# A change to a kernel

A Trainium2 kernel in raw Bass. Each change is traced through the code before it is run; then its result is given, and at the end why.

## The inputs

From the reference program:

~~~python
D_MODEL = 1024
BATCH = 1
SEQ = 128
DEPTH = 1
DEC_BATCH = 1
DEC_SEQ = 1024
PAST_LEN = 128
GRID_W = 64
H_A = 8
N_A = 64
D_A = H_A * N_A
H_B = 8
N_B = 64
D_B = H_B * N_B
LORA_W = 64
LORA_A = 64
LORA_G = 128
D_A_COLS = 3 * D_A + LORA_W + LORA_A + LORA_G
D_IN = D_A_COLS + 3 * D_B
WIN_R = 8
WIN_C = 16
N_EXPERTS = 16
EC_FACTOR = 2
D_EXPERT = 2816
RMS_EPS = 1e-6
GN_EPS = 64e-5
ATTN_SCALE = N_B ** -0.5
NEG_INF = -1e30
kernel_name = 'hybrid_rwkv7_natten_ec_diffusion_step'
_drawn_inputs = setup_inputs
def setup_inputs(seed: int = 0) -> dict:
    key = jax.random.key(seed)
    ks = jax.random.split(key, 40)
    nrm = lambda i, shape, s: jax.random.normal(ks[i], shape, jnp.float32) * s
    return {
        'x_prompt': nrm(0, (BATCH, SEQ, D_MODEL), 1.0),
        'x_sample': nrm(1, (DEC_BATCH, DEC_SEQ, D_MODEL), 1.0),
        'cache_na_k': nrm(2, (DEC_BATCH, DEPTH, PAST_LEN, H_B, N_B), 1.0),
        'cache_na_v': nrm(3, (DEC_BATCH, DEPTH, PAST_LEN, H_B, N_B), 1.0),
        'state_rwkv': nrm(4, (DEC_BATCH, DEPTH, 2, H_A, N_A, N_A), 0.5),
        'c': nrm(5, (DEC_BATCH, D_MODEL), 1.0),
        'c_ctx': nrm(6, (D_MODEL,), 1.0),
        'final_norm_g': 1.0 + nrm(7, (D_MODEL,), 0.05),
        'norm1_g': 1.0 + nrm(8, (DEPTH, D_MODEL), 0.05),
        'norm2_g': 1.0 + nrm(9, (DEPTH, D_MODEL), 0.05),
        'w_mod': nrm(10, (DEPTH, D_MODEL, 6 * D_MODEL), D_MODEL ** -0.5),
        'b_mod': nrm(11, (DEPTH, 6 * D_MODEL), 0.01),
        'w_in': nrm(12, (DEPTH, D_MODEL, D_IN), D_MODEL ** -0.5),
        'mu_prev': jax.random.uniform(ks[13], (DEPTH, D_A_COLS), jnp.float32, 0.0, 0.5),
        'mu_next': jax.random.uniform(ks[14], (DEPTH, D_A_COLS), jnp.float32, 0.0, 0.5),
        'w0': nrm(15, (DEPTH, 2, D_A), 0.5),
        'w_up': nrm(16, (DEPTH, 2, LORA_W, D_A), LORA_W ** -0.5),
        'a0': nrm(17, (DEPTH, 2, D_A), 0.5),
        'a_up': nrm(18, (DEPTH, 2, LORA_A, D_A), LORA_A ** -0.5),
        'g_up': nrm(19, (DEPTH, LORA_G, D_A), LORA_G ** -0.5),
        'k_k': 0.85 + nrm(20, (DEPTH, D_A), 0.05),
        'k_a': 1.0 + nrm(21, (DEPTH, D_A), 0.05),
        'r_k': nrm(22, (DEPTH, H_A, N_A), 0.1),
        'gn_g': 1.0 + nrm(23, (DEPTH, D_A), 0.05),
        'gn_b': nrm(24, (DEPTH, D_A), 0.01),
        'rpb': nrm(25, (DEPTH, H_B, 2 * WIN_R - 1, 2 * WIN_C - 1), 0.1),
        'w_out': nrm(26, (DEPTH, D_MODEL, D_MODEL), D_MODEL ** -0.5),
        'router': nrm(27, (DEPTH, D_MODEL, N_EXPERTS), D_MODEL ** -0.5),
        'e_gate': nrm(28, (DEPTH, N_EXPERTS, D_MODEL, D_EXPERT), D_MODEL ** -0.5),
        'e_up': nrm(29, (DEPTH, N_EXPERTS, D_MODEL, D_EXPERT), D_MODEL ** -0.5),
        'e_down': nrm(30, (DEPTH, N_EXPERTS, D_EXPERT, D_MODEL), D_EXPERT ** -0.5),
    }
def setup_inputs(seed=0):
    import zlib
    import numpy as np
    out = dict(_drawn_inputs(seed))
    spreads = {}
    factors = {'state_rwkv': 6.437, 'b_mod': 2.846, 'gn_g': 2.879, 'gn_b': 23.551, 'rpb': 3.77}
    for name, (base, spread) in spreads.items():
        noise = np.random.default_rng([zlib.crc32(name.encode()), seed]).standard_normal(out[name].shape)
        drawn = base * np.exp(spread * noise) if base else spread * noise
        out[name] = __import__('jax').numpy.asarray(drawn.astype(out[name].dtype))
    for name, factor in factors.items():
        out[name] = (out[name] * factor).astype(out[name].dtype)
    return out
~~~

## The kernel

This version passes the check below. Parts that the changes do not touch are left out, as marked.

~~~python
from contextlib import ExitStack
import concourse.bass as bass
from concourse import mybir
F32 = mybir.dt.float32
BF16 = mybir.dt.bfloat16
I32 = mybir.dt.int32
U32 = mybir.dt.uint32
ALU = mybir.AluOpType
ACT = mybir.ActivationFunctionType
AX = mybir.AxisListType
P = 128
D = 1024
KD = D // P
NS = 1024
NP = 128
NT = NS + NP
TILES = NT // P
CH = 64
CHUNKS = NT // CH
HEADS = 8
HN = 64
DA = HEADS * HN
PAIRS = HEADS // 2
# ... lines 24 to 38 left out
DECAY = 0.6065306597126334
PIECES = [(0, 512), (512, 512), (1024, 128)]
# ... lines 41 to 46 stand in the diff
        self.passed = nc.alloc_semaphore("passed")
        self.bank = [ctx.enter_context(nc.psum_tensor(f"bank{i}", [P, 512], F32)) for i in range(8)]
    def sb(self, name, shape, dt=F32, ctx=None):
        return (ctx or self.ctx).enter_context(self.nc.sbuf_tensor(name, shape, dt))
    def sem(self, name):
        self.sems.append(self.nc.alloc_semaphore(name))
        return self.sems[-1]
# ... lines 54 to 62 left out
    def __init__(self, eng, sem, chip=None):
        self.eng, self.sem, self.base, self.count, self.chip = eng, sem, 0, 0, chip
# ... lines 65 to 79 left out
def head(K, A):
    nc = K.nc
    GC = 2048
    GROUPS = 6 * D // GC
    WB = 8
    TW = 32
    CT = GC // 512
    ctx = ExitStack()
    with ctx:
        def sb(name, shape, dt=F32):
            return K.sb("h_" + name, shape, dt, ctx=ctx)
        def sem(name):
            return K.sem("h_" + name)
        vrows = sb("vrows", [V_ROWS, P])
        bias = sb("bias", [P, GROUPS, 512])
# ... lines 95 to 100 left out
        low = sb("low", [P, 2, P])
# ... lines 102 to 109 stand in the diff
        w_in = [sem(f"w_in{i}") for i in range(WB)]
# ... lines 111 to 114 left out
        slab, mm_ok, mod_ok, mt_ps, s1_ok, out_ok = (sem(n) for n in ("slab_used", "mod_mm", "mod_ok", "modT_psum",
# ... lines 116 to 121 stand in the diff
                wv = A["w_mod"].rearrange("l (k p) n -> p (l k) n", p=P)
                def slabs(first, last):
                    for n in range(first, last):
                        if n >= WB:
                            sp.wait_ge(slab, n - WB + 1)
                        g, k = divmod(n, KD)
                        sp.dma_start(wbuf[n % WB][:, :], wv[:, k, g * GC:(g + 1) * GC]).then_inc(w_in[n % WB], 16)
# ... lines 129 to 133 left out
                for j in range(CT):
# ... lines 135 to 141 stand in the diff
                        part, k = 2 * g + j // 2, 4 * (j % 2)
                        sp.dma_start(bass.AP(tensor=K.dram["mod_rows"].tensor, offset=part * 2 * D + k * 2 * P,
# ... lines 144 to 149 stand in the diff
                for col, value in ((0, EPS), (1, KK_EPS), (2, GN_EPS)):
                    pool.memset(K.eps[:, col:col + 1], value)
# ... lines 152 to 154 left out
                pool.memset(bias[:, :, :], 0.0).then_inc(bias_0, 1)
# ... lines 156 to 174 left out
            def _(act):
# ... lines 176 to 191 left out
                for i in range(TILES):
# ... lines 193 to 195 left out
                    nc.scalar.activation(K.hT[:, 4:8, i * P:(i + 1) * P],
                                         bank[1 + 2 * (i % 3)][:, :].rearrange("p (k t) -> p k t", t=P),
                                         ACT.Copy).then_inc(a_ok, 1)
                act.wait_ge(s1_ok, 1)
# ... lines 200 to 207 stand in the diff
                link = Link(dve, v_chain)
                link(V.memset(cond[:, :, :], 0.0))
                dve.wait_ge(v_t, 1)
                V.tensor_copy(K.vecT[:, :], bank[6][:, 0:V_ROWS]).then_inc(vec_ok, 1)
# ... lines 212 to 225 left out
                def biased(g):
                    dve.wait_ge(mm_ok, g + 1)
                    V.tensor_tensor(mod[:, g, :], bank[6 + g % 2][:, :], bias[:, g, :], ALU.add).then_inc(mod_ok, 1)
# ... lines 229 to 242 left out
                V.tensor_tensor(K.s1[:, :, :], K.s1[:, :, :], g, ALU.mult).then_inc(s1_ok, 1)
                dve.wait_ge(s1_ok, 1)
# ... lines 245 to 252 stand in the diff
                for h in range(2):
# ... lines 254 to 256 left out
                for lev in range(6):
                    link(V.tensor_scalar(cmp[:, :], xorf[:, :], float(2 ** (lev + 1)), None, ALU.is_lt))
                    link(V.scalar_tensor_tensor(cmp[:, :], xorf[:, :], float(2 ** lev), cmp[:, :], ALU.is_ge, ALU.mult))
                    for d in range(2):
                        for h in range(2):
                            hs = slice(h * CH, (h + 1) * CH)
# ... lines 263 to 270 stand in the diff
                pe.wait_ge(rows_in, 16 * 14)
# ... lines 272 to 284 left out
                for g in range(GROUPS):
                    if g == 2:
                        pe.wait_ge(mod_ok, 1)
                    for k in range(KD):
                        n = g * KD + k
                        pe.wait_ge(w_in[n % WB], 16 * (n // WB + 1))
                        for j in range(CT):
                            last = nc.tensor.matmul(bank[6 + g % 2][TW * j:TW * (j + 1), :], cond[:, k, :],
# ... lines 293 to 298 stand in the diff
                        pe.wait_ge(mod_ok, 1)
# ... lines 300 to 303 left out
                        pe.wait_ge(s1_ok, 1)
# ... lines 305 to 318 stand in the diff
            return K.sb("r_" + name, shape, dt, ctx=ctx)
# ... lines 320 to 336 stand in the diff
        Q, R = [QR[d][:, 0, :] for d in range(2)], [QR[d][:, 1, :] for d in range(2)]
        B, KB = ([sb(f"{n}{d}", [P, NT]) for d in range(2)] for n in "BK")
# ... lines 339 to 349 left out
        Z, U, S, SK, ST = (sb(n, [P, 2, HN]) for n in ("Z", "U", "S", "SK", "ST"))
        HS = [slice(h * HN, (h + 1) * HN) for h in range(2)]
        bank = K.bank
        def sem(name):
            return K.sem("r_" + name)
        w_in = [sem(f"w_in{i}") for i in range(2)]
        up_in, st_in = sem("up_in"), sem("state_in")
        prow_ok, rpb_in, spread_ok = sem("prow_ok"), sem("rpb_in"), sem("spread_ok")
        rawd = sem("raw_copied")
        shifted = sem("shifted")
        lora_ok = sem("lora_ok")
        v_chain = sem("dve_chain")
        piece_ok, sel_in, sel_ok = sem("piece_projected"), sem("selT_in"), sem("selT_ok")
# ... lines 363 to 369 left out
        var_ps, root_ok, prep_ok, pair_ok = sem("var_psum"), sem("root_ok"), sem("prep_ok"), sem("pair_ok")
# ... lines 371 to 385 left out
        w_in_v = A["w_in"].rearrange("l (k p) n -> p (l k) n", p=P)
# ... lines 387 to 393 left out
# ... lines 394 to 434 stand in the diff
                            sp.dma_start(wblk[i][:, :, :], w_in_v[:, :, c:c + P]).then_inc(w_in[i], 16)
                    sp.wait_ge(st_out, p + 1)
                    for d in range(2):
                        sp.dma_start(A["new_s"][0, 0, d, 2 * p:2 * p + 2, :, :]
# ... lines 439 to 446 stand in the diff
                    for c in pieces:
                        at, n = PIECES[c]
                        for kc in chunks:
                            last = nc.tensor.matmul(bank[first + c][:, 0:n], wblk[buf][:, kc, :],
                                                    K.hT[:, kc, at:at + n], start=(kc == 0), stop=(kc == KD - 1))
                        if KD - 1 in chunks:
                            last.then_inc(piece_ok, 1)
# ... lines 454 to 468 left out
                def heads_back(first):
                    for j in range(3):
                        rows = slice(32 * j, 32 * (j + 1))
# ... lines 472 to 483 stand in the diff
                        for hs in HS:
                            last = nc.tensor.matmul(bank[6][hs, d * HN:(d + 1) * HN], S[hs, d, :], K.idc[hs, :],
# ... lines 486 to 501 left out
                for p in range(PAIRS):
# ... lines 503 to 511 stand in the diff
                    project(0, 3, pieces=[0], chunks=range(4, KD))
                    project(0, 3, pieces=[1])
                    if p:
# ... lines 515 to 524 stand in the diff
                    pe.wait_ge(ag_ok, p * 2 + 1)
                    gates(1, slice(0, HN)).then_inc(wg_ps, 1)
# ... lines 527 to 540 stand in the diff
                        for hs in HS:
                            last = nc.tensor.matmul(bank[6][hs, d * HN:(d + 1) * HN], ST[hs, d, :], K.idc[hs, :],
                                                    start=True, stop=True)
                    last.then_inc(st_t, 1)
# ... lines 545 to 551 stand in the diff
                            at = piece(d, 2 * g + i)
                            for q, src in enumerate((B[d], KB[d])):
# ... lines 554 to 659 left out
                    def state_S(j):
# ... lines 661 to 674 left out
# ... lines 675 to 681 stand in the diff
# ... lines 682 to 721 left out
                        if g < GR:
                            level_Y(g, 4)
                            PV_KV(g)
# ... lines 725 to 732 stand in the diff
                    for c, (at, m) in enumerate(PIECES):
                        dst = at + SAMPLE if at < NS else PROMPT
                        last = nc.scalar.activation(raw[:, dst:dst + m], bank[first + c][:, 0:m], ACT.Copy)
                    last.then_inc(rawd, 1)
                def full(out, first, func, **kw):
                    for c, (at, m) in enumerate(PIECES):
                        last = nc.scalar.activation(out[:, at:at + m], bank[first + c][:, 0:m], func, **kw)
# ... lines 740 to 754 stand in the diff
                    return last
                def finish(p):
# ... lines 757 to 759 left out
                    nc.scalar.activation(rs[0:96, :], bank[0][0:96, 0:THIRD], ACT.Sqrt, bias=K.eps[0:96, 2:3],
                                         scale=1.0 / HN).then_inc(root_ok, 1)
                for p in range(PAIRS):
                    pv, pc = pv2[p % 2], pc2[p % 2]
                    def block_piece(i, c):
# ... lines 765 to 772 stand in the diff
                        if c == 2:
                            last.then_inc(rawd, 1)
                    def decays(d):
# ... lines 776 to 780 left out
                        nc.scalar.activation(e12[:, d, :], mid[:, d, 1, :], ACT.Exp,
                                             scale=-DECAY).then_inc(exps_ok, 1)
                    if p:
                        finish(p - 1)
# ... lines 785 to 790 stand in the diff
                    gates(aa, bias=pv[:, 8:9]).then_inc(ag_ok, 1)
                    act.wait_ge(pair_ok, p + 1)
                    act.wait_ge(ag_ok, p * 2 + 1)
# ... lines 794 to 800 stand in the diff
                      .then_inc(nroot_ok, 1)
                    act.wait_ge(wg_ps, p * 2 + 2)
                    gates(sig, bias=pv[:, 7:8]).then_inc(wg_ok, 1)
# ... lines 804 to 871 left out
            def _(pool):
                pool.memset(prow[:, :], 0.0).then_inc(prow_ok, 1)
# ... lines 874 to 880 stand in the diff
                    pool.wait_ge(aff_ok, p * 2 + 2)
                    nc.gpsimd.tensor_tensor(kds[:, :], kds[:, :], aa[:, :], ALU.add).then_inc(kds_ok, 1)
            @block.vector
# ... lines 884 to 894 stand in the diff
                    link(last)
                def neighbours(out, mp, mn):
                    for s, at, n in SEGS:
                        last = V.scalar_tensor_tensor(out[:, at:at + n], raw[:, s - 1:s - 1 + n], mp,
                                                      out[:, at:at + n], ALU.mult, ALU.add)
                    link(last)
                    for s, at, n in SEGS:
# ... lines 902 to 915 stand in the diff
                                       [:, :, p:p + 1].rearrange("p v q -> p (v q)")))
# ... lines 917 to 922 stand in the diff
                    V.tensor_copy(ST[:, :, :].rearrange("p d n -> p (d n)"), bank[6][:, 0:P]).then_inc(st_out, 1)
                    dve.wait_ge(o_ok, p * STEPS + STEPS)
                    V.tensor_tensor(t0[:, :], t0[:, :], t1[:, :], ALU.add).then_inc(y_sum, 1)
# ... lines 926 to 957 left out
                def cumulated(p, d):
# ... lines 959 to 972 left out
                    if d:
                        V.tensor_tensor(t0[:, :], t1[:, :], sig[:, :], ALU.add).then_inc(exps_in, 1)
                    else:
# ... lines 976 to 988 stand in the diff
# ... lines 989 to 991 left out
# ... lines 992 to 998 stand in the diff
# ... lines 999 to 1009 left out
# ... lines 1010 to 1016 stand in the diff
# ... lines 1017 to 1136 left out
def attention(K, A):
    nc = K.nc
    ctx = ExitStack()
# ... lines 1140 to 1153 left out
    with ctx:
        def sb(name, shape, dt=F32):
            return K.sb("t_" + name, shape, dt, ctx=ctx)
        def sem(name):
            return K.sem("t_" + name)
        wblk = K.wblk + [sb("wq", [P, KD, P])]
# ... lines 1160 to 1172 left out
        bank = K.bank
        w_in = [sem(f"w_in{i}") for i in range(3)]
        ck_in, cv_in, tab_in = sem("ckeys_in"), [sem(f"cvals_in{i}") for i in range(2)], [sem(f"tab_in{i}") for i in range(2)]
        tab_ok = sem("tab_ok")
        proj, t_ps, t_ok = sem("proj"), sem("tok_psum"), sem("tok_ok")
# ... lines 1178 to 1182 left out
        o_ps, o_ok, wo_in = sem("O_psum"), sem("O_ok"), sem("wo_in")
# ... lines 1184 to 1190 stand in the diff
            return p * per + i
        with nc.Block() as block:
# ... lines 1193 to 1267 left out
            def _(pe):
# ... lines 1269 to 1288 left out
                def token_major(p, u):
                    out = turn_bank(p, u)
                    if u == 5:
                        pe.wait_ge(k_ok, count(p, 3, 3))
                        if p == 0:
                            pe.wait_ge(t_ok, 2)
                        nc.tensor.transpose(out[:, 0:P], k[p % 2][:, NS:NT], K.ident[:, :]).then_inc(t_ps, 1)
                        return
                    pe.wait_ge(v_ok, count(p, 3, u + 1))
                    if p == 0 and u == 2:
                        pe.wait_ge(t_ok, 1)
                    for i, t in enumerate(range(4 * u, min(4 * u + 4, TILES))):
                        last = nc.tensor.transpose(out[:, i * P:(i + 1) * P], v[:, t * P:(t + 1) * P], K.ident[:, :])
                    if u == 2:
                        pe.wait_ge(ck_in, 16 * (p + 1))
                        last = nc.tensor.transpose(out[:, P:2 * P], ckrow[:, :], K.ident[:, :])
                    last.then_inc(t_ps, 1)
# ... lines 1306 to 1353 left out
                def weighted(U):
# ... lines 1355 to 1364 left out
                    for j, (at, n, vals, b) in enumerate(todo):
                        for h, hs in enumerate(HS):
# ... lines 1367 to 1376 stand in the diff
# ... lines 1377 to 1392 left out
            def _(act):
                def keys(p, c):
                    at, m = PIECES[c]
                    act.wait_ge(proj, count(p, 9, 4 + c))
                    nc.scalar.activation(k[p % 2][:, at:at + m], piece_bank(p, 3 + c)[:, 0:m], ACT.Copy).then_inc(k_ok, 1)
                def token_major(p, u):
                    act.wait_ge(t_ps, count(p, 4, TURNS.index(u) + 1))
                    src = turn_bank(p, u)
                    if u < 2:
                        nc.scalar.activation(vtok[p % 2][:, 4 * u:4 * u + 4, :].rearrange("p a b -> p (a b)"), src[:, :],
                                             ACT.Copy).then_inc(t_ok, 1)
                    elif u == 2:
                        nc.scalar.activation(vtok[p % 2][:, TILES - 1, :], src[:, 0:P], ACT.Copy)
                        nc.scalar.activation(ck[p % 2][:, :], src[:, P:2 * P], ACT.Copy).then_inc(t_ok, 1)
                    else:
                        if p:
                            act.wait_ge(kv_st, 32 * p)
                        nc.scalar.activation(kout[:, :], src[:, 0:P], ACT.Copy).then_inc(t_ok, 1)
# ... lines 1411 to 1425 left out
                def normalised(U, h):
                    i, n = 2 * (U % NU) + h, width(U)
                    act.wait_ge(r_ok, 2 * U + h + 1)
                    nc.scalar.activation(pr[U % 2][h][:, 0:n], pr[U % 2][h][:, 0:n], ACT.Copy,
                                         scale=st[:, 2, i:i + 1]).then_inc(n_ok, 1)
                def heads_out(U):
# ... lines 1432 to 1443 stand in the diff
                for h in range(2):
# ... lines 1445 to 1534 left out
def mod_row(K, part, s, n=P):
# ... lines 1536 to 1538 left out
    ctx = ExitStack()
    with ctx:
        def sb(name, shape, dt=F32):
            return K.sb("o_" + name, shape, dt, ctx=ctx)
        def sem(name):
            return K.sem("o_" + name)
# ... lines 1545 to 1550 left out
        junk = sb("junk", [P, D])
# ... lines 1552 to 1554 left out
        bank = K.bank
# ... lines 1556 to 1712 left out
    ctx = ExitStack()
# ... lines 1714 to 1757 left out
def experts(K, A):
    nc = K.nc
    ctx = ExitStack()
    DUO = 2
    ND = FB // DUO
    DEPTH = 6
# ... lines 1764 to 1766 left out
        def sb(name, shape, dt=F32):
            return K.sb("e_" + name, shape, dt, ctx=ctx)
        def sem(name):
            return K.sem("e_" + name)
# ... lines 1771 to 1784 left out
        bank = K.bank
        w_in = [sem(f"w_in{i}") for i in range(DEPTH)]
# ... lines 1787 to 2097 left out
                def scaled(e, j):
                    n = slice(j * 512, (j + 1) * 512)
                    dve.wait_ge(y_ps, 2 * e + j + 1)
                    if e and j == 0:
                        dve.wait_ge(sc, 16 * e)
                    V.scalar_tensor_tensor(ye[:, n], bank[3 + j][:, :], K.gate[:, e:e + 1], gt2[:, n], ALU.mult,
                                           ALU.mult).then_inc(s_ok, 1)
# ... lines 2105 to 2188 left out
def trunk(nc, A):
    ctx = ExitStack()
    with ctx:
        K = Chip(nc, ctx)
# ... lines 2193 to 2196 left out
        K.ident = K.sb("ident", [P, P])
        K.eps = K.sb("eps", [P, 3])
        K.vecT = K.sb("vecT", [P, V_ROWS])
        K.modT = K.sb("modT", [P, 16, 2])
        K.s1 = K.sb("s1", [P, KD, 2])
        K.affT = K.sb("affT", [NE, NT])
        K.idx = K.sb("idx", [P, NE], U32)
        K.idxp = K.sb("idxp", [CAPP, NE], U32)
        K.gate = K.sb("gate", [P, NE])
        K.gatep = K.sb("gatep", [CAPP, NE])
        K.idxq = K.sb("idxq", [P, 2], U32)
        K.gateq = K.sb("gateq", [P, 2])
        mixed = ExitStack()
        with mixed:
# ... lines 2211 to 2213 left out
            K.yA = K.sb("yA", [P, PAIRS, NT], ctx=mixed)
            K.wblk = [K.sb(f"wblk{i}", [P, KD, P], ctx=mixed) for i in range(2)]
            scan = ExitStack()
            with scan:
                K.head_ones = K.sb("head_ones", [P, P], ctx=scan)
                K.idc = K.sb("idc", [P, CH], ctx=scan)
# ... lines 2220 to 2225 stand in the diff
                K.next_stage()
# ... lines 2227 to 2240 left out
def kernel(**inputs):
# ... lines 2242 to 2245 left out
    arrays, A = {}, {}
    for name in _INS:
        a = np.ascontiguousarray(inputs[name])
        arrays["in_" + name] = a
        A[name] = nc.dram_tensor("in_" + name, a.shape, mybir.dt.from_np(a.dtype), kind="ExternalInput").ap()
    for name, shape in _OUTS:
        A[name] = nc.dram_tensor("out_" + name, shape, F32, kind="ExternalOutput").ap()
# ... lines 2253 to 2255 left out
~~~

## The check

Each version is built for the chip and then run in the instruction-level simulator with its race detector on. The run must end, and the outputs must be finite and agree with the reference within bounds. A version can fail by a data race, a semaphore race, a deadlock, NaN or inf, wrong values, a read of memory that it has not written, or a refusal by the build. The simulator fills memory that was never written with NaN and refuses most reads of bytes that still belong to an earlier tile.

## Change 1, to the kernel above

~~~diff
--- before.py
+++ after.py
@@ -41,6 +41,9 @@
 V_MUP, V_MUN, V_W0, V_A0, V_KK, V_KA, V_RK, V_GG, V_GB = 0, 12, 24, 32, 40, 44, 48, 52, 56
 V_MUPL, V_MUNL, V_C, V_G1, V_ROWS = 60, 62, 64, 80, 88
 SH1, SC1, GT1, SH2, SC2, GT2 = range(6)
+RAW_WIDTH, SAMPLE, PROMPT = NT + 3, 1, NS + 2
+SEGS = ((SAMPLE, 0, NS), (PROMPT, NS, NP))
+BLK = 3 * PAIRS
 class Chip:
     def __init__(self, nc, ctx):
         self.nc, self.ctx, self.dram, self.sems = nc, ctx, {}, []
@@ -102,8 +105,8 @@
         tri = sb("tri", [P, 2, 2, P], BF16)
         cmp = sb("cmp", [P, P])
         xt = [sb(f"x{i}", [P, D]) for i in range(TILES)]
-        xn = [sb(f"xn{i}", [P, D]) for i in range(2)]
-        junk = [sb(f"junk{i}", [P, D]) for i in range(2)]
+        spare = K.yA[:, :, :].rearrange("p a b -> p (a b)")
+        xn, junk = ([spare[:, (2 * j + i) * D:(2 * j + i + 1) * D] for i in range(2)] for j in range(2))
         ss = sb("ss", [P, 4, TILES])
         bank = K.bank
         rows_in, bias_in, bias_0 = sem("rows_in"), sem("bias_in"), sem("bias_zeroed")
@@ -116,6 +119,11 @@
                                                                       "scales_ok", "rows_stored"))
         sq_ok, ms_ok, rt_ok, rc_ok, xn_ok = (sem(n) for n in ("sumsq", "meansq", "root", "recip", "xn_ok"))
         t_ok, d_ok, a_ok = sem("transposed"), sem("dve_half"), sem("act_half")
+        hd_ok, ha_ok = sem("h_scaled_dve"), sem("h_scaled_act")
+        wl_in, up_in, wk_in = [sem(f"low_rank_in{i}") for i in range(2)], sem("up_in"), sem("keys_in")
+        low_ps, raw_ok, zero_ok, shift_ok, tanh_ok = (sem(n) for n in ("low_rank_psum", "low_rank_raw", "raw_zeroed",
+                                                                       "low_rank_shifted", "tanh_ok"))
+        KORDER = [k // 2 + 4 * (k % 2) for k in range(KD)]
         with nc.Block() as block:
             @block.sync
             def _(sp):
@@ -135,7 +143,18 @@
                     sp.dma_start(bias[TW * j:TW * j + 2, :, :],
                                  bass.AP(tensor=A["b_mod"].tensor, offset=j * 512, ap=[[0, 2], [GC, GROUPS], [1, 512]]))\
                       .then_inc(bias_in, 16)
-                slabs(KD, GROUPS * KD)
+                w_in_v = A["w_in"].rearrange("l (k p) n -> p (l k) n", p=P)
+                for i in range(2):
+                    c = (BLK + i) * P
+                    sp.dma_start(K.wblk[i][:, :, :], w_in_v[:, :, c:c + P]).then_inc(wl_in[i], 16)
+                for d in range(2):
+                    sp.dma_start(K.wup[d][0:HN, :], A["w_up"][0, d, :, 0:P]).then_inc(up_in, 16)
+                    sp.dma_start(K.wup[d][HN:P, :], A["a_up"][0, d, :, 0:P]).then_inc(up_in, 16)
+                sp.dma_start(K.gup[:, :], A["g_up"][0, :, 0:P]).then_inc(up_in, 16)
+                slabs(KD, GROUPS * KD - 2)
+                sp.wait_ge(low_ps, 1)
+                sp.dma_start(K.wblk[0][:, :, :], w_in_v[:, :, DA:DA + P]).then_inc(wk_in, 16)
+                slabs(GROUPS * KD - 2, GROUPS * KD)
                 for g in range(GROUPS):
                     sp.wait_ge(mod_ok, g + 1)
                     for j in range(CT):
@@ -144,6 +163,8 @@
                                              ap=[[P, 2], [2 * P, 4], [1, P]]),
                                      mod[TW * j:TW * j + 2, g, :].rearrange("s (k p) -> s k p", p=P)).then_inc(out_ok, 16)
                 sp.wait_ge(out_ok, 16 * GROUPS * CT)
+                sp.wait_ge(up_in, 16 * 5)
+                sp.wait_ge(wk_in, 16)
             @block.gpsimd
             def _(pool):
                 link = Link(pool, g_chain)
@@ -200,8 +221,17 @@
                 act.wait_ge(a_ok, TILES)
                 for k in range(4, 8):
                     for s, at, n in ((0, 0, NS), (1, NS, NP)):
-                        nc.scalar.activation(K.hT[:, k, at:at + n], K.hT[:, k, at:at + n], ACT.Identity,
-                                             scale=K.s1[:, k, s:s + 1], bias=K.modT[:, SH1 * 8 + k, s:s + 1])
+                        last = nc.scalar.activation(K.hT[:, k, at:at + n], K.hT[:, k, at:at + n], ACT.Identity,
+                                                    scale=K.s1[:, k, s:s + 1], bias=K.modT[:, SH1 * 8 + k, s:s + 1])
+                    last.then_inc(ha_ok, 1)
+                act.wait_ge(zero_ok, 1)
+                act.wait_ge(low_ps, 1)
+                for c, (at, m) in enumerate(PIECES):
+                    to = at + SAMPLE if at < NS else PROMPT
+                    last = nc.scalar.activation(K.raw[:, to:to + m], bank[c][:, 0:m], ACT.Copy)
+                last.then_inc(raw_ok, 1)
+                act.wait_ge(shift_ok, 1)
+                nc.scalar.activation(K.lora[0:HN, :], K.lora[0:HN, :], ACT.Tanh).then_inc(tanh_ok, 1)
             @block.vector
             def _(dve):
                 V = nc.vector
@@ -245,8 +275,9 @@
                 dve.wait_ge(d_ok, TILES)
                 for k in range(4):
                     for s, at, n in ((0, 0, NS), (1, NS, NP)):
-                        V.tensor_scalar(K.hT[:, k, at:at + n], K.hT[:, k, at:at + n], K.s1[:, k, s:s + 1],
-                                        K.modT[:, SH1 * 8 + k, s:s + 1], ALU.mult, ALU.add)
+                        last = V.tensor_scalar(K.hT[:, k, at:at + n], K.hT[:, k, at:at + n], K.s1[:, k, s:s + 1],
+                                               K.modT[:, SH1 * 8 + k, s:s + 1], ALU.mult, ALU.add)
+                    last.then_inc(hd_ok, 1)
                 dve.wait_ge(consts, 1)
                 link(V.tensor_tensor(xori[:, :], rowi[:, :], coli[:, :], ALU.bitwise_xor))
                 link(V.tensor_copy(xorf[:, :], xori[:, :]))
@@ -263,8 +294,21 @@
                             last = V.scalar_tensor_tensor(K.level[hs, d, lev, :], cmp[hs, hs], -1.0, low[hs, d, hs],
                                                           ALU.mult, ALU.mult)
                     link(last)
-                    if lev == 3:
-                        biased(1)
+                V.memset(K.raw[:, :], 0.0).then_inc(zero_ok, 1)
+                link(V.tensor_tensor(K.lc[:, :], K.vecT[:, V_MUPL:V_MUPL + 2], K.vecT[:, V_MUNL:V_MUNL + 2], ALU.add))
+                link(V.tensor_scalar(K.lc[:, :], K.lc[:, :], -1.0, 1.0, ALU.mult, ALU.add))
+                biased(1)
+                dve.wait_ge(raw_ok, 1)
+                for s, at, n in SEGS:
+                    last = V.tensor_scalar(K.lora[:, at:at + n], K.raw[:, s:s + n], K.lc[:, 0:1], None, ALU.mult)
+                link(last)
+                for way, col in ((-1, V_MUPL), (1, V_MUNL)):
+                    for s, at, n in SEGS:
+                        last = V.scalar_tensor_tensor(K.lora[:, at:at + n], K.raw[:, s + way:s + way + n],
+                                                      K.vecT[:, col:col + 1], K.lora[:, at:at + n], ALU.mult, ALU.add)
+                    if way < 0:
+                        link(last)
+                last.then_inc(shift_ok, 1)
                 biased(2)
             @block.tensor
             def _(pe):
@@ -293,6 +337,17 @@
                                                     wbuf[n % WB][:, j * 512:(j + 1) * 512],
                                                     start=(k == 0), stop=(k == KD - 1))
                         last.then_inc(slab, 1)
+                        if g:
+                            kc = KORDER[k]
+                            if k == 0:
+                                pe.wait_ge(wl_in[g - 1], 16)
+                            if g == 1:
+                                pe.wait_ge(hd_ok if kc < 4 else ha_ok, kc % 4 + 1)
+                            for c, (at, n) in enumerate(PIECES):
+                                last = nc.tensor.matmul(bank[3 * (g - 1) + c][:, 0:n], K.wblk[g - 1][:, kc, :],
+                                                        K.hT[:, kc, at:at + n], start=(k == 0), stop=(k == KD - 1))
+                            if k == KD - 1:
+                                last.then_inc(low_ps, 1)
                     pe.wait_ge(slab, (g + 1) * KD)
                     pe.sem_inc(mm_ok, 1)
                     if g == 0:
@@ -305,14 +360,11 @@
 def rwkv(K, A):
     nc = K.nc
     ctx = ExitStack()
-    PW = NT + 3
-    SAMPLE, PROMPT = 1, NS + 2
     LV = 5
     GR = TILES
     STEPS = 2 * GR
     LAST = 2 * (GR - 1) - 1
     ORDER = (1, 0, 2)
-    BLK = 3 * PAIRS
     THIRD, DUP = NT // 3, 16
     with ctx:
         def sb(name, shape, dt=F32):
@@ -320,17 +372,13 @@
         HD, TABW = HEADS * (2 * WR - 1), P
         wblk = K.wblk
         prow = sb("prow", [HD, TABW])
-        lora = sb("lora", [P, NT])
+        lora, raw, wup, gup = K.lora, K.raw, K.wup, K.gup
         sigg = sb("sigg", [P, NT])
-        wup = [sb(f"wup{d}", [P, P]) for d in range(2)]
-        gup = sb("gup", [P, P])
         pv2 = [sb(f"pairvec{i}", [P, 15]) for i in range(2)]
         pc2 = [sb(f"pairconst{i}", [P, 6]) for i in range(2)]
         selT = sb("selT", [P, P])
         rs = sb("rs", [P, THIRD])
         gate = sb("gate", [P, NT])
-        lc = sb("loraconst", [P, 2])
-        raw = sb("raw", [P, PW])
         r, k, v, kk, kds, t0, t1, sig, aa = (sb(n, [P, NT]) for n in
                                              ("r", "k", "v", "kk", "kds", "t0", "t1", "sig", "aa"))
         QR = [sb(f"QR{d}", [P, 2, NT]) for d in range(2)]
@@ -394,41 +442,41 @@
         with nc.Block() as block:
             @block.sync
             def _(sp):
-                for i in range(2):
-                    c = (BLK + i) * P
-                    sp.dma_start(wblk[i][:, :, :], w_in_v[:, :, c:c + P]).then_inc(w_in[i], 16)
+                def gate_weights(p):
+                    for d in range(2):
+                        sp.dma_start(wup[d][0:HN, :], A["w_up"][0, d, :, p * P:(p + 1) * P]).then_inc(up_in, 16)
+                        sp.dma_start(wup[d][HN:P, :], A["a_up"][0, d, :, p * P:(p + 1) * P]).then_inc(up_in, 16)
+                    sp.dma_start(gup[:, :], A["g_up"][0, :, p * P:(p + 1) * P]).then_inc(up_in, 16)
+                def gate_weights(p):
+                    for d in range(2):
+                        sp.dma_start(wup[d][0:HN, :], A["w_up"][0, d, :, p * P:(p + 1) * P]).then_inc(up_in, 16)
+                        sp.dma_start(wup[d][HN:P, :], A["a_up"][0, d, :, p * P:(p + 1) * P]).then_inc(up_in, 16)
+                    sp.dma_start(gup[:, :], A["g_up"][0, :, p * P:(p + 1) * P]).then_inc(up_in, 16)
+                def receptance_weights(p):
+                    sp.dma_start(wblk[1][:, :, :], w_in_v[:, :, p * P:(p + 1) * P]).then_inc(w_in[1], 16)
+                receptance_weights(0)
+                for j in range(3):
+                    sp.dma_start(selT[32 * j:32 * (j + 1), :], K.head_ones[HN - DUP:HN + DUP, :]).then_inc(sel_in, 16)
                 sp.wait_ge(prow_ok, 1)
                 sp.dma_start(prow[:, 48:48 + 2 * WC - 1],
                              A["rpb"].rearrange("l h a b -> (l h a) b")).then_inc(rpb_in, 16)
-                sp.wait_ge(piece_ok, 3)
-                sp.dma_start(wblk[0][:, :, :], w_in_v[:, :, DA:DA + P]).then_inc(w_in[0], 16)
                 sp.wait_ge(rpb_in, 16)
                 sp.dma_start(bass.AP(tensor=K.dram["spread"].tensor, offset=0,
                                      ap=[[TABW, HD], [HD * TABW, GRID], [1, TABW]]),
                              prow[:, :].unsqueeze(1).broadcast_to([HD, GRID, TABW])).then_inc(spread_ok, 16)
-                for j in range(3):
-                    sp.dma_start(selT[32 * j:32 * (j + 1), :], K.head_ones[HN - DUP:HN + DUP, :]).then_inc(sel_in, 16)
-                def loads(p):
-                    sp.dma_start(wblk[1][:, :, :], w_in_v[:, :, p * P:(p + 1) * P]).then_inc(w_in[1], 16)
-                    for d in range(2):
-                        sp.dma_start(wup[d][0:HN, :], A["w_up"][0, d, :, p * P:(p + 1) * P]).then_inc(up_in, 16)
-                        sp.dma_start(wup[d][HN:P, :], A["a_up"][0, d, :, p * P:(p + 1) * P]).then_inc(up_in, 16)
-                    sp.dma_start(gup[:, :], A["g_up"][0, :, p * P:(p + 1) * P]).then_inc(up_in, 16)
-                sp.wait_ge(pair_ok, 1)
-                sp.wait_ge(piece_ok, 6)
-                loads(0)
                 for p in range(PAIRS):
                     for d in range(2):
                         sp.dma_start(ST[:, d, :], A["state_rwkv"][0, 0, d, 2 * p:2 * p + 2, :, :]
                                      .rearrange("a v k -> (a v) k")).then_inc(st_in, 16)
+                    sp.wait_ge(piece_ok, 3 * (p * 3 + 1))
+                    sp.dma_start(wblk[0][:, :, :], w_in_v[:, :, p * P + 2 * DA:p * P + 2 * DA + P]).then_inc(w_in[0], 16)
                     sp.wait_ge(piece_ok, 3 * (p * 3 + 3))
-                    sp.dma_start(wblk[0][:, :, :], w_in_v[:, :, p * P + 2 * DA:p * P + 2 * DA + P]).then_inc(w_in[0], 16)
-                    sp.wait_ge(piece_ok, 3 * (p * 3 + 5))
                     if p + 1 < PAIRS:
                         sp.dma_start(wblk[0][:, :, :], w_in_v[:, :, p * P + DA + P:p * P + DA + 2 * P])\
                           .then_inc(w_in[0], 16)
                         sp.wait_ge(gate_ps, p + 1)
-                        loads(p + 1)
+                        receptance_weights(p + 1)
+                        gate_weights(p + 1)
                     else:
                         for i in range(2):
                             c = ACOLS + (2 - i) * DA
@@ -439,8 +487,8 @@
                                      .rearrange("a v k -> (a v) k"), ST[:, d, :]).then_inc(st_st, 16)
                     sp.wait_ge(st_st, p * 32 + 32)
                 sp.wait_ge(spread_ok, 16)
-                sp.wait_ge(w_in[0], 16 * (2 * PAIRS + 2))
-                sp.wait_ge(w_in[1], 16 * (PAIRS + 2))
+                sp.wait_ge(w_in[0], 16 * (2 * PAIRS))
+                sp.wait_ge(w_in[1], 16 * (PAIRS + 1))
             @block.tensor
             def _(pe):
                 def project(buf, first, pieces=range(3), chunks=range(KD)):
@@ -472,12 +520,7 @@
                         last = nc.tensor.matmul(bank[first + j][:, 0:THIRD], selT[rows, :], rs[rows, :],
                                                 start=True, stop=True)
                     return last
-                for i in range(2):
-                    pe.wait_ge(w_in[i], 16)
-                    project(i, 3 * i)
-                pe.wait_ge(rawd, 2)
-                pe.wait_ge(lora_ok, 2)
-                pe.wait_ge(sel_ok, 1)
+                pe.wait_ge(rawd, 1)
                 def finish_first(p):
                     pe.wait_ge(s_ok, p * (STEPS + 1) + STEPS + 1)
                     for d in range(2):
@@ -503,9 +546,11 @@
                     if p:
                         finish_first(p - 1)
                         pe.wait_ge(st_out, p)
-                    pe.wait_ge(up_in, p * 80 + 80)
+                    if p:
+                        pe.wait_ge(up_in, p * 80)
                     gates(0, slice(0, HN)).then_inc(wg_ps, 1)
-                    pe.wait_ge(w_in[0], p * 32 + 32)
+                    if p:
+                        pe.wait_ge(w_in[0], p * 32)
                     project(0, 3, pieces=[0], chunks=range(0, 4))
                     if p:
                         finish_var(p - 1)
@@ -515,10 +560,10 @@
                         finish_back(p - 1)
                     pe.wait_ge(wg_ok, p * 2 + 1)
                     project(0, 3, pieces=[2])
-                    pe.wait_ge(rawd, p * 3 + 3)
+                    pe.wait_ge(rawd, p * 3 + 2)
                     gates(0, slice(HN, P)).then_inc(ag_ps, 1)
                     pe.wait_ge(pair_ok, p + 1)
-                    pe.wait_ge(w_in[1], p * 16 + 32)
+                    pe.wait_ge(w_in[1], p * 16 + 16)
                     project(1, 0, pieces=[0])
                     pe.wait_ge(sq_ok, p + 1)
                     head_sums(kk, 3).then_inc(norm_ps, 1)
@@ -527,14 +572,18 @@
                     project(1, 0, pieces=[1])
                     pe.wait_ge(nrs_ok, p + 1)
                     pe.wait_ge(wg_ok, p * 2 + 2)
+                    if p == 0:
+                        pe.wait_ge(sel_ok, 1)
                     heads_back(3).then_inc(nback_ps, 1)
                     project(1, 0, pieces=[2])
                     pe.wait_ge(kk_ok, p + 1)
                     gates(1, slice(HN, P)).then_inc(ag_ps, 1)
-                    pe.wait_ge(rawd, p * 3 + 4)
-                    pe.wait_ge(w_in[0], p * 32 + 48)
+                    pe.wait_ge(rawd, p * 3 + 3)
+                    pe.wait_ge(w_in[0], p * 32 + 16)
                     project(0, 0, pieces=[0])
                     pe.wait_ge(ag_ok, p * 2 + 2)
+                    if p == 0:
+                        pe.wait_ge(lora_ok, 1)
                     full(gup[:, :], sigg, 3).then_inc(gate_ps, 1)
                     pe.wait_ge(st_in, p * 32 + 32)
                     for d in range(2):
@@ -545,7 +594,7 @@
                     project(0, 0, pieces=[1, 2])
                     pe.wait_ge(prep_ok, p + 1)
                     pe.wait_ge(rq_ok, p * 2 + 2)
-                    pe.wait_ge(rawd, p * 3 + 5)
+                    pe.wait_ge(rawd, p * 3 + 4)
                     pe.wait_ge(gate_ok, p + 1)
                     def M_products(g, d):
                         for i in range(2):
@@ -675,7 +724,7 @@
                         last.then_inc(ops, 1)
                     for d in range(2):
                         M_products(0, d)
-                    pe.wait_ge(shifted, p * 3 + 6)
+                    pe.wait_ge(shifted, p * 3 + 4)
                     v_major()
                     pe.wait_ge(v_ok, p * 3 + 2)
                     for g in range(GR + 1):
@@ -725,8 +774,13 @@
                             level_X(g, 5)
                             level_Y(g, 5)
                 finish_first(PAIRS - 1)
+                pe.wait_ge(w_in[0], 16 * (2 * PAIRS))
+                project(0, 3, pieces=[0], chunks=range(0, 6))
                 finish_var(PAIRS - 1)
+                project(0, 3, pieces=[0], chunks=range(6, KD))
+                project(0, 3, pieces=[1])
                 finish_back(PAIRS - 1)
+                project(0, 3, pieces=[2])
             @block.scalar
             def _(act):
                 def copy_raw(first):
@@ -740,15 +794,7 @@
                     return last
                 def flat(ap):
                     return ap.rearrange("p a b -> p (a b)")
-                act.wait_ge(shifted, 1)
-                act.wait_ge(piece_ok, 3)
-                copy_raw(0)
-                act.wait_ge(shifted, 2)
-                nc.scalar.activation(lora[0:HN, :], lora[0:HN, :], ACT.Tanh).then_inc(lora_ok, 1)
-                act.wait_ge(piece_ok, 6)
                 copy_raw(3)
-                act.wait_ge(shifted, 3)
-                nc.scalar.activation(sigg[:, :], sigg[:, :], ACT.Sigmoid).then_inc(lora_ok, 1)
                 def gates(out, **kw):
                     for b, col, (at, n) in ((6, 0, PIECES[0]), (7, 0, PIECES[1]), (5, 2 * P, PIECES[2])):
                         last = nc.scalar.activation(out[:, at:at + n], bank[b][:, col:col + n], ACT.Sigmoid, **kw)
@@ -765,8 +811,8 @@
                         first, out, j = (3, 0, 0)[i], (k, r, v)[i], ORDER[i]
                         at, m = PIECES[c]
                         if c == 0:
-                            act.wait_ge(shifted, p * 3 + (3 + i))
-                        act.wait_ge(piece_ok, 3 * (p * 3 + 2 + i) + c + 1)
+                            act.wait_ge(shifted, p * 3 + (1 + i))
+                        act.wait_ge(piece_ok, 3 * (p * 3 + i) + c + 1)
                         nc.scalar.activation(out[:, at:at + m], bank[first + c][:, 0:m], ACT.Copy, scale=pc[:, j:j + 1])
                         dst = at + SAMPLE if at < NS else PROMPT
                         last = nc.scalar.activation(raw[:, dst:dst + m], bank[first + c][:, 0:m], ACT.Copy)
@@ -785,6 +831,9 @@
                     act.wait_ge(pv_ok, p + 1)
                     act.wait_ge(wg_ps, p * 2 + 1)
                     gates(sig, bias=pv[:, 6:7]).then_inc(wg_ok, 1)
+                    if p == 0:
+                        act.wait_ge(shifted, 1)
+                        nc.scalar.activation(sigg[:, :], sigg[:, :], ACT.Sigmoid).then_inc(lora_ok, 1)
                     for c in range(3):
                         block_piece(0, c)
                     act.wait_ge(ag_ps, p * 2 + 1)
@@ -794,7 +843,7 @@
                     nc.scalar.activation(kds[:, :], aa[:, :], ACT.Identity, scale=pv[:, 11:12],
                                          bias=pc[:, 3:4]).then_inc(aff_ok, 1)
                     decays(0)
-                    act.wait_ge(shifted, p * 3 + 4)
+                    act.wait_ge(shifted, p * 3 + 2)
                     nc.scalar.activation(kk[:, :], k[:, :], ACT.Square, scale=pv[:, 10:11]).then_inc(sq_ok, 1)
                     act.wait_ge(norm_ps, p + 1)
                     nc.scalar.activation(rs[0:96, :], bank[3][0:96, 0:THIRD], ACT.Sqrt, bias=K.eps[0:96, 1:2])\
@@ -874,7 +923,7 @@
                 for p in range(PAIRS):
                     for d in range(2):
                         pool.wait_ge(exps_ok, p * 2 + (d + 1))
-                        pool.wait_ge(shifted, p * 3 + 5)
+                        pool.wait_ge(shifted, p * 3 + 3)
                         pool.wait_ge(kk_ok, p + 1)
                         nc.gpsimd.tensor_tensor(Q[d][:, :], Q[d][:, :], kk[:, :], ALU.mult)
                         nc.gpsimd.tensor_tensor(R[d][:, :], R[d][:, :], r[:, :], ALU.mult).then_inc(rq_ok, 1)
@@ -884,11 +933,7 @@
             def _(dve):
                 link = Link(dve, v_chain)
                 V = nc.vector
-                V.memset(raw[:, :], 0.0).then_inc(shifted, 1)
                 V.memset(ST[:, :, :], 0.0).then_inc(pair_ok, 1)
-                link(V.tensor_tensor(lc[:, :], K.vecT[:, V_MUPL:V_MUPL + 2], K.vecT[:, V_MUNL:V_MUNL + 2], ALU.add))
-                link(V.tensor_scalar(lc[:, :], lc[:, :], -1.0, 1.0, ALU.mult, ALU.add))
-                SEGS = ((SAMPLE, 0, NS), (PROMPT, NS, NP))
                 def scaled(out, c0):
                     for s, at, n in SEGS:
                         last = V.tensor_scalar(out[:, at:at + n], raw[:, s:s + n], c0, None, ALU.mult)
@@ -902,14 +947,6 @@
                         last = V.scalar_tensor_tensor(out[:, at:at + n], raw[:, s + 1:s + 1 + n], mn,
                                                       out[:, at:at + n], ALU.mult, ALU.add)
                     last.then_inc(shifted, 1)
-                for i, out in enumerate((lora, sigg)):
-                    dve.wait_ge(rawd, i + 1)
-                    scaled(out, lc[:, i:i + 1])
-                    neighbours(out, K.vecT[:, V_MUPL + i:V_MUPL + i + 1], K.vecT[:, V_MUNL + i:V_MUNL + i + 1])
-                dve.wait_ge(sel_in, 48)
-                V.tensor_scalar(selT[0:96, :], selT[0:96, :], 1.0 / DUP, None, ALU.mult).then_inc(sel_ok, 1)
-                tot = lambda ap, at: ap[:, :].rearrange("p (c t) -> p c t", t=CH)[:, :, at:at + 1]
-                wide = lambda ap: ap[:, :].rearrange("p (c t) -> p c t", t=CH)
                 def constants(p):
                     pv, pc = pv2[p % 2], pc2[p % 2]
                     link(V.tensor_copy(pv[:, :], K.vecT[:, 0:60].rearrange("p (v q) -> p v q", q=PAIRS)
@@ -917,6 +954,14 @@
                     link(V.tensor_tensor(pc[:, 0:3], pv[:, 0:3], pv[:, 3:6], ALU.add))
                     V.tensor_scalar(pc[:, 0:3], pc[:, 0:3], -1.0, 1.0, ALU.mult, ALU.add)
                     V.tensor_scalar(pc[:, 3:4], pv[:, 11:12], -1.0, 1.0, ALU.mult, ALU.add).then_inc(pv_ok, 1)
+                constants(0)
+                dve.wait_ge(rawd, 1)
+                scaled(sigg, K.lc[:, 1:2])
+                neighbours(sigg, K.vecT[:, V_MUPL + 1:V_MUPL + 2], K.vecT[:, V_MUNL + 1:V_MUNL + 2])
+                dve.wait_ge(sel_in, 48)
+                V.tensor_scalar(selT[0:96, :], selT[0:96, :], 1.0 / DUP, None, ALU.mult).then_inc(sel_ok, 1)
+                tot = lambda ap, at: ap[:, :].rearrange("p (c t) -> p c t", t=CH)[:, :, at:at + 1]
+                wide = lambda ap: ap[:, :].rearrange("p (c t) -> p c t", t=CH)
                 def finish(p):
                     pv = pv2[p % 2]
                     dve.wait_ge(st_t, p * 2 + 2)
@@ -976,13 +1021,12 @@
                         link(V.tensor_tensor(wide(t0), wide(t0), mid[:, d, 0, :].unsqueeze(2).broadcast_to([P, CHUNKS, CH]),
                                              ALU.subtract))
                         V.tensor_tensor(t1[:, :], t0[:, :], sig[:, :], ALU.subtract).then_inc(exps_in, 1)
-                constants(0)
                 cumulated_scan(0, 0)
                 for p in range(PAIRS):
                     pv, pc = pv2[p % 2], pc2[p % 2]
                     def block(i, out):
                         j = ORDER[i]
-                        dve.wait_ge(rawd, p * 3 + (3 + i))
+                        dve.wait_ge(rawd, p * 3 + (2 + i))
                         neighbours(out, pv[:, j:j + 1], pv[:, 3 + j:4 + j])
                     def products(d):
                         dve.wait_ge(exps_ok, p * 2 + (d + 1))
@@ -992,7 +1036,7 @@
                     dve.wait_ge(pair_ok, p + 1)
                     cumulated(p, 0)
                     block(0, k)
-                    dve.wait_ge(shifted, p * 3 + 4)
+                    dve.wait_ge(shifted, p * 3 + 2)
                     products(0)
                     dve.wait_ge(aff_ok, p * 2 + 1)
                     V.tensor_tensor(KB[0][:, :], KB[0][:, :], kds[:, :], ALU.mult)
@@ -1010,7 +1054,7 @@
                     dve.wait_ge(aa_used, p * 2 + 1)
                     link(V.tensor_tensor(B[0][:, :], B[0][:, :], kk[:, :], ALU.mult))
                     block(1, r)
-                    dve.wait_ge(shifted, p * 3 + 5)
+                    dve.wait_ge(shifted, p * 3 + 3)
                     products(1)
                     dve.wait_ge(aa_used, p * 2 + 2)
                     V.tensor_tensor(B[1][:, :], B[1][:, :], kk[:, :], ALU.mult)
@@ -1184,7 +1228,7 @@
         w_in_v = A["w_in"].rearrange("l (k p) n -> p (l k) n", p=P)
         L = HD * TABW
         def piece_bank(p, n):
-            return bank[(0, 1, 2, 3, 4, 5, 0, 1, 2)[n]] if p == 0 else bank[7]
+            return bank[(3, 4, 5, 0, 1, 2, 3, 4, 5)[n]] if p == 0 else bank[7]
         def turn_bank(p, u):
             return bank[6] if p == 0 and u in (1, 5) else bank[7]
         def count(p, per, i):
@@ -1367,10 +1411,11 @@
                             last = nc.tensor.matmul(bank[6][hs, 0:P], vals[:, hs], pt[h][0:n, b, :],
                                                     start=(j == 0), stop=(j == len(todo) - 1))
                     last.then_inc(o_ps, 1)
-                for n in range(9):
+                pe.sem_inc(proj, 3)
+                for n in range(3, 9):
                     piece(0, n, range(KD))
-                    if n in (1, 2, 3):
-                        token_major(0, n - 1)
+                    if n in (3, 4, 5):
+                        token_major(0, n - 3)
                     if n == 6:
                         token_major(0, 5)
                 scores(0)
@@ -1432,12 +1477,9 @@
                     p, u = divmod(U, NU)
                     act.wait_ge(o_ps, U + 1)
                     nc.scalar.activation(K.yB[:, p, u * P:(u + 1) * P], bank[6][:, 0:P], ACT.Copy).then_inc(o_ok, 1)
-                token_major(0, 0)
-                token_major(0, 1)
-                keys(0, 0)
-                token_major(0, 2)
-                keys(0, 1)
-                keys(0, 2)
+                for c in range(3):
+                    token_major(0, c)
+                    keys(0, c)
                 token_major(0, 5)
                 for h in range(2):
                     exponentials(0, h)
@@ -2220,6 +2262,11 @@
                 K.causal = K.sb("causal", [P, 2, 2, CH], BF16, ctx=scan)
                 K.level = K.sb("level", [P, 2, 6, CH], BF16, ctx=scan)
                 K.scan_keep = K.sb("scan_keep", [P, NT], BF16, ctx=scan)
+                K.raw = K.sb("raw", [P, RAW_WIDTH], ctx=scan)
+                K.lora = K.sb("lora", [P, NT], ctx=scan)
+                K.lc = K.sb("loraconst", [P, 2], ctx=scan)
+                K.wup = [K.sb(f"wup{d}", [P, P], ctx=scan) for d in range(2)]
+                K.gup = K.sb("gup", [P, P], ctx=scan)
                 head(K, A)
                 K.next_stage()
                 rwkv(K, A)
~~~

### Trace

1. The hunks in order.
- Globals: `RAW_WIDTH, SAMPLE, PROMPT`, `SEGS`, `BLK` move to module level.
- Head buffers: `xn`, `junk` become views of `K.yA`.
- Head semaphores: `hd_ok, ha_ok, wl_in, up_in, wk_in, low_ps, raw_ok, zero_ok, shift_ok, tanh_ok`.
- Head SP: loads `K.wblk`, `K.wup`, `K.gup`, and later `wblk[0]` with keys.
- Head Act and DVE: increments on the hT scaling, raw copy, tanh, shift of `K.lora`; `biased(1)` moves.
- Head PE: low-rank products in banks 0-2 (g=1) and 3-5 (g=2).
- `rwkv` allocations: `lora, raw, wup, gup, lc` come from `K`.
- `rwkv` SP: first loads and waits rewritten.
- `rwkv` PE, Act, Pool, DVE: thresholds of `rawd`, `shifted`, `piece_ok`, `w_in`, `up_in` shifted; constants(0) earlier.
- `rwkv` tail: attention's value projection into banks 3-5.
- Attention: `piece_bank` rotated, `proj` raised by 3, order of turns changed.
- Trunk: six buffers added to `scan`.

2. Space and views. `K.yA` holds 4*1152 = 4608 floats per partition; the views end at 4*1024 = 4096. The head drops 16384 bytes and takes 4620+4608+8+1024+512 = 10772, so it shrinks; `rwkv` trades its own buffers for the same ones. Nothing printed needs `yA` until `rwkv` finishes a pair. Closed.

3. Head products, g=1. KORDER is 0,4,1,5,2,6,3,7. k=0 waits `hd_ok` 1; k=1 waits `ha_ok` 1; k=7 waits `ha_ok` 4. Increments come once per k on each engine, so g=2 needs no more. Weights: `wl_in[0]` then `wl_in[1]` at 16. Then is the bank-1 write at k=0 ordered after Act's copy of tile 6 out of `bank[1 + 2 * (i % 3)]`? `hd_ok` follows `d_ok`, which is DVE's half only. Act's own order to PE at that point would lie in the left-out lines 193 to 195, 272 to 284 or 300 to 303, which do not show. This stays open and carries no verdict.

4. Head progress. SP issues slabs up to n=21, needing `slab` 14, then waits `low_ps` 1, which PE reaches at n=15. The later slabs 22 and 23 are needed only in g=2. DVE waits `raw_ok`; Act needs `zero_ok` and `low_ps` 1, both issued without that wait. `biased(1)` needs `mm_ok` 2, which PE reaches after `hd_ok` and `ha_ok`. No cycle.

5. Raw shift. Width is 1155; samples lie in 1..1024, prompt in 1026..1153, so columns 0, 1025 and 1154 stay zero from the memset. Act's `zero_ok` wait orders the copy after it. The same zeros serve `copy_raw(3)` in `rwkv`, from banks 3-5 filled in g=2. Sound.

6. `rwkv` counts. `rawd`: 1 from `copy_raw(3)`, then 3p+2, 3p+3, 3p+4 for k, r, v; DVE waits `p * 3 + (2 + i)`. `shifted`: 1 for `sigg`, then 3p+2..3p+4; Act waits `p * 3 + (1 + i)`. `piece_ok` is 9 per pair: SP waits 9p+3 and 9p+9. `w_in[0]` gets two loads a pair: v0 at 16, k1 at 32, v1 at 48, matching `p * 32 + 16` and `p * 32`; total 8 loads, the final wait. `w_in[1]`: 1+3+1 = 5 = PAIRS+1. `up_in` for p=1 is 80, five loads; p=0's came in the head, where SP waits for them. The second `gate_weights` definition repeats the first. Counts agree.

7. Waits that left with the removed SP lines. The old text had:
`sp.wait_ge(pair_ok, 1)`, `sp.wait_ge(piece_ok, 6)`, `loads(0)`, then the state loads. The new text removes the first two. What did `pair_ok` 1 guard? DVE's first instruction is
`V.memset(ST[:, :, :], 0.0).then_inc(pair_ok, 1)`, and the loop at p=0 issues
`sp.dma_start(ST[:, d, :], A["state_rwkv"]...).then_inc(st_in, 16)` for d=0 and 1. Both write every byte of `ST`.

8. Could another wait on SP order them? Before the p=0 state loads, SP performs `receptance_weights(0)`, three `selT` loads, `sp.wait_ge(prow_ok, 1)`, the rpb load, `sp.wait_ge(rpb_in, 16)`, the spread store. `prow_ok` comes from Pool's `prow` memset, Pool's first act, with no tie to DVE. `rpb_in` comes from SP's own DMA. The waits on `piece_ok` come after the state loads are issued. The block's start orders nothing either, since the memset is inside the same block. DVE itself does not wait on `st_in` before the memset.

9. Consumers: PE waits `pair_ok` p+1 and `st_in` 32 before it reads `ST`, so it is ordered after both writers, yet that says nothing between the two. The Trainium skill's architecture overview states that engines run in parallel and meet only through semaphores, and unsynced access to one memory is a hazard. So the memset and the two DMAs on `ST` at p=0 have no order in either direction. In time the memset of 128 floats per partition probably lands long before the DMA, so values would likely be right; the race is in the ordering. For p=1 the reload follows `sp.wait_ge(st_st, p * 32 + 32)`, which is ordered.

10. Tail and attention. PE waits `w_in[0]` 128 before the value block; bank 3 is written before `finish_var`, 4 after it and 5 after `finish_back`, as within the pair loop. `piece_bank` gives 3,4,5 for n=0..2, and `proj` begins at 3. Act's turns 0,1,2 with keys alternate in PE's order of pieces 3,4,5; turn 2 waits `t_ok` 1 for bank 7 and turn 5 waits `t_ok` 2 for bank 6. PE piece 6 reuses bank 3 after turn 2 waited `v_ok` 3. No cycle appears.

11. Weighing. The counts, space and progress hold. The removed `pair_ok` wait leaves two writes to `ST`, one by DVE and one by DMA, with no semaphore path between them, on every schedule and in fully printed lines. The bank-1 question is only possible, and is of the same class. The forecast is that the race detector reports a data race, most plainly on `ST`.

Verdict before the run: it fails with a data race (chance of passing: 5 in 100).

### Result

The version failed with a data race.

~~~text
RaceCondition: Single-core race (core 0)
WRITE(r_ST) without proper synchronization with prior op WRITE(r_ST) which is DVE instruction #105, but this WRITE is only synchronized with DVE instructions through #104. The current op is SDMA packets on HWDGE queue of SP (qSPDynamicHW) engines 0,1,2,3,4,5,6,7,8,9,10,11,12,13,14,15 (#63 on engine 0).
Prior Instruction I-11896 : DVE Memset out=[dt.float32@r_ST_set:[[128, 128], [1, 128]]] mode=Const constant=0  update:S[r_pair_ok]++1
Current Instruction I-784 :  SP DMACopy out=[dt.float32@r_ST_set:[[128, 128], [1, 64]]] in=[dt.float32@in_state_rwkv_set:[[64, 128], [1, 64]]] queue=qSPDynamicHW mode=Copy oob_is_err=True cce_op=AluOpType.bypass single_packet=False ant_dge_precooked=True  update:S[r_state_in]+=16
~~~

## Trying a fix

Steps 7 to 9 found this fault: the DVE Memset I-11896 that raises `r_pair_ok`, instruction #105, and the SP load I-784 from `in_state_rwkv` both write `r_ST`, while the load is ordered only through DVE #104, once `sp.wait_ge(pair_ok, 1)` is gone.

~~~diff
--- before.py
+++ after.py
@@ -465,4 +465,5 @@
                                      ap=[[TABW, HD], [HD * TABW, GRID], [1, TABW]]),
                              prow[:, :].unsqueeze(1).broadcast_to([HD, GRID, TABW])).then_inc(spread_ok, 16)
+                sp.wait_ge(pair_ok, 1)
                 for p in range(PAIRS):
                     for d in range(2):
~~~

The wait orders both p=0 loads of `ST` after the memset. That memset is DVE's first instruction in the block and waits for nothing, so no cycle can form, and no count or buffer changes. Later reloads already follow `st_st`. The remaining risk is a second fault in the tail or in attention, where `piece_bank` and the turns changed and some waits are left out; the printed counts agree, so passing is likely. Chance of passing: 83 in 100.

The patched version passed the check.

The run confirms that one wait on `pair_ok` before the loads closes the race and that no further fault in this version stops the check; the patched version was not run on a chip. This cures the fault: both writes to `ST` remain, in a fixed order. It gives up only the freedom to issue the first two state loads before DVE's memset completes, and keeps the rest of the change.

## Why change 1 failed

Separate engines are ordered only by semaphores, as the Trainium skill's architecture overview states. Before the change, SP waited for `pair_ok` at 1 before the first state loads. That wait ordered them after DVE's memset, though it stood beside `loads(0)`.

On a chip, a memset landing after a load would zero initial state. It comes first on DVE, while the loads follow a completed DMA, so that is unlikely but not excluded; not run.

The trace in hindsight. The forecast before the run was right. Steps 7 to 9 decided it: they found the lost `pair_ok` wait and showed that no SP wait left before the first state loads reaches DVE's memset. One clause of step 10 is inexact: the tail writes chunks 0 to 5 of bank 3 before `finish_var` and chunks 6 and 7 after it, so bank 3 is only begun before it; the verdict does not rest on this. Recounted: 10772 bytes, `slab` 14 for slab 21, `low_ps` at n=15, eight `w_in[0]` loads and five of `w_in[1]` all agree with the code. Step 3's doubt about bank 1 rested on left-out lines; the patched version keeps those lines and the simulator did not object, which settles it for the checker only. The counts in steps 4, 6 and 10 likewise stand in the patched version. Step 9's view that the memset probably lands first is a guess about timing; not run.

To carry over. When a wait is deleted, check every later access that its engine makes or issues as a DMA, not only the one beside the wait. Each access that the wait ordered after a conflicting access of another engine needs another semaphore path.
